# A change to a kernel

A Trainium2 kernel in raw Bass. Each change is traced through the code before it is run; then its result is given, and at the end why.

## The inputs

From the reference program:

~~~python
D_MODEL = 1024
BATCH = 1
SEQ = 128
DEPTH = 1
DEC_BATCH = 1
DEC_SEQ = 1024
PAST_LEN = 128
F32 = jnp.float32
GRID_W = 64
EPS = 1e-6
NEG = -1e30
M_HEADS = 4
M_WIDTH = D_MODEL // 2
M_DH = M_WIDTH // M_HEADS
M_CHUNK = 64
A_HEADS = 8
A_KV = 2
A_REP = A_HEADS // A_KV
A_DH = (D_MODEL // 2) // A_HEADS
WINDOW = 128
BLOCK = 128
ROPE_BASE = 10000.0
IN_SIZES = (M_WIDTH, M_WIDTH, M_WIDTH, M_WIDTH, 4 * M_HEADS, A_HEADS * A_DH, A_KV * A_DH, A_KV * A_DH)
IN_COLS = 4 * M_WIDTH + 4 * M_HEADS + (A_HEADS + 2 * A_KV) * A_DH
N_KEYS = 128
N_EXPERTS = N_KEYS * N_KEYS
P_HEADS = 8
P_DKEY = 256
P_HALF = P_DKEY // 2
P_TOPK = 16
P_TOKBLK = 128
kernel_name = 'hybrid_mlstm_swa_peer_diffusion_step'
_drawn_inputs = setup_inputs
def setup_inputs(seed: int = 0) -> dict:
    key = jax.random.key(seed)
    ks = jax.random.split(key, 28)
    def nrm(k, shape, s=1.0):
        return (s * jax.random.normal(k, shape)).astype(F32)
    gate_base = jnp.tile(jnp.repeat(jnp.array([0.0, 3.0], F32), M_HEADS), 2)
    return {
        'x_prompt': nrm(ks[0], (BATCH, SEQ, D_MODEL)),
        'x_sample': nrm(ks[1], (DEC_BATCH, DEC_SEQ, D_MODEL)),
        'c': nrm(ks[2], (DEC_BATCH, D_MODEL)),
        'cache_attn_k': nrm(ks[3], (DEC_BATCH, DEPTH, PAST_LEN, A_KV, A_DH)),
        'cache_attn_v': nrm(ks[4], (DEC_BATCH, DEPTH, PAST_LEN, A_KV, A_DH)),
        'state_mlstm_C': nrm(ks[5], (DEC_BATCH, DEPTH, 2, M_HEADS, M_DH, M_DH)),
        'state_mlstm_n': nrm(ks[6], (DEC_BATCH, DEPTH, 2, M_HEADS, M_DH)),
        'state_mlstm_m': nrm(ks[7], (DEC_BATCH, DEPTH, 2, M_HEADS)),
        'c_ctx': nrm(ks[8], (D_MODEL,)),
        'w_ada': nrm(ks[9], (DEPTH, D_MODEL, 6 * D_MODEL), D_MODEL ** -0.5),
        'b_ada': nrm(ks[10], (DEPTH, 6 * D_MODEL), 0.01),
        'norm1_g': 1.0 + nrm(ks[11], (DEPTH, D_MODEL), 0.05),
        'norm2_g': 1.0 + nrm(ks[12], (DEPTH, D_MODEL), 0.05),
        'w_in': nrm(ks[13], (DEPTH, D_MODEL, IN_COLS), D_MODEL ** -0.5),
        'b_gates': gate_base + nrm(ks[14], (DEPTH, 4 * M_HEADS), 0.5),
        'mh_norm_g': 1.0 + nrm(ks[15], (DEPTH, M_WIDTH), 0.05),
        'q_norm_g': 1.0 + nrm(ks[16], (DEPTH, A_DH), 0.05),
        'k_norm_g': 1.0 + nrm(ks[17], (DEPTH, A_DH), 0.05),
        'sink_logits': nrm(ks[18], (DEPTH, A_HEADS)),
        'w_out': nrm(ks[19], (DEPTH, D_MODEL, D_MODEL), D_MODEL ** -0.5),
        'peer_w_q': nrm(ks[20], (DEPTH, D_MODEL, P_HEADS * P_DKEY), D_MODEL ** -0.5),
        'peer_sub_a': nrm(ks[21], (DEPTH, N_KEYS, P_HALF), P_HALF ** -0.5),
        'peer_sub_b': nrm(ks[22], (DEPTH, N_KEYS, P_HALF), P_HALF ** -0.5),
        'peer_u': nrm(ks[23], (DEPTH, N_EXPERTS, D_MODEL), D_MODEL ** -0.5),
        'peer_v': nrm(ks[24], (DEPTH, N_EXPERTS, D_MODEL), P_HEADS ** -0.5),
    }
def setup_inputs(seed=0):
    import zlib
    import numpy as np
    out = dict(_drawn_inputs(seed))
    spreads = {}
    factors = {'state_mlstm_C': 5.638,
     'state_mlstm_n': 8.0,
     'state_mlstm_m': 8.0,
     'mh_norm_g': 3.198,
     'q_norm_g': 7.988,
     'sink_logits': 44.354}
    for name, (base, spread) in spreads.items():
        noise = np.random.default_rng([zlib.crc32(name.encode()), seed]).standard_normal(out[name].shape)
        drawn = base * np.exp(spread * noise) if base else spread * noise
        out[name] = __import__('jax').numpy.asarray(drawn.astype(out[name].dtype))
    for name, factor in factors.items():
        out[name] = (out[name] * factor).astype(out[name].dtype)
    return out
~~~

## The kernel

This version passes the check below. Parts that the changes do not touch are left out, as marked.

~~~python
from contextlib import ExitStack
from itertools import chain
import numpy as np
import concourse.bass as bass
from concourse import mybir
ALU = mybir.AluOpType
ACT = mybir.ActivationFunctionType
AX = mybir.AxisListType
F32 = mybir.dt.float32
U32 = mybir.dt.uint32
P = 128
D = 1024
KD = D // P
TILES = 9
COND = 2
MH, MW = 4, 512
AH, AKV, ADH = 8, 2, 64
QKH = AH + AKV
PH, TOPK = 8, 16
SLOTS = PH * TOPK
GROUP = 8
NSIDE = 2 * PH
ADA = 6 * D
IN_COLS = 4 * MW + QKH * ADH + AKV * ADH + 4 * MH
C_Q, C_K, C_V, C_O, C_A, C_R = (i * 512 for i in range(6))
REST = IN_COLS - C_R
EPS = 1e-6
NEG = -1e30
C1 = P + 1
NC = 2
TOKS = P // NC
SPAN = SLOTS // NC
# ... lines 33 to 35 left out
    def __init__(self, eng, sem, per=0, t=0, tick=None):
        self.eng, self.sem, self.base, self.k, self.tick = eng, sem, t * per, 0, tick
    def link(self, ins):
        self.k += 1
        ins.then_inc(self.sem, 1)
        self.eng.wait_ge(self.sem, self.base + self.k)
        if self.tick is not None:
            self.eng.sem_inc(self.tick, 1)
def conditioning(nc, g, io):
    CH = 512
    NCH = ADA // CH
    RING = 3
    with ExitStack() as ctx:
        def sb(name, shape, dt=F32):
            return ctx.enter_context(nc.sbuf_tensor(name, shape, dt))
        def sem(name):
            return ctx.enter_context(nc.semaphore(name))
# ... lines 53 to 63 left out
        acc = [ctx.enter_context(nc.psum_tensor(f"ada_acc{j}", [P, CH], F32)) for j in range(RING)]
        colT = ctx.enter_context(nc.psum_tensor("ada_colT", [P, 4, KD, COND], F32))
        rowB = [ctx.enter_context(nc.psum_tensor(f"ada_rowB{j}", [P, CH], F32)) for j in range(2)]
# ... lines 67 to 197 left out
def project_in(nc, g, io):
    with ExitStack() as ctx:
        def sb(name, shape, dt=F32):
            return ctx.enter_context(nc.sbuf_tensor(name, shape, dt))
        def sem(name):
            return ctx.enter_context(nc.semaphore(name))
        def psum(name):
            return ctx.enter_context(nc.psum_tensor(name, [P, 512], F32))
# ... lines 206 to 249 left out
        MID = 6
        with nc.Block() as block:
# ... lines 252 to 255 left out
                def load(t, first=False):
                    if not first:
                        sp.wait_ge(s_xT, t)
                    sp.dma_start(xn[:], io.x[t]).then_inc(s_x, 16)
                    if not first:
                        sp.wait_ge(s_rope, t)
                    sp.dma_start(trig[:], io.trig[t]).then_inc(s_trig, 16)
# ... lines 263 to 268 left out
                def tile(t):
                    pool.wait_ge(s_x, t * 16 + 16)
                    pool.tensor_tensor(xn[:], xn[:], g.rstd[:, bass.ds(t, 1)].to_broadcast([P, D]),
                                       ALU.mult).then_inc(s_xn, 1)
                    pool.wait_ge(s_normed, t + 1)
                    pool.sem_inc(g.s_tick, 1)
                    src = heads[:, 0:QKH * ADH].rearrange("p (h s c) -> p h s c", s=2, c=ADH // 4)
                    dst = turned[:].rearrange("p (h s c) -> p h s c", s=2, c=ADH // 4)
                    pool.tensor_copy(dst[:, :, 0, :], src[:, :, 1, :])
                    pool.tensor_copy(dst[:, :, 1, :], src[:, :, 0, :]).then_inc(s_swap, 1)
# ... lines 279 to 282 left out
            def _(pe):
                pe.wait_ge(g.s_w_in, 16 * KD)
                def tile(t, first=False):
# ... lines 286 to 293 left out
                    for b, (c0, n) in enumerate(((C_A, 512), (C_R, REST), (C_Q, 512), (C_K, 512), (C_V, 512), (C_O, 512))):
                        if b >= 3 or not first:
                            if b < 2:
                                pe.wait_ge(s_za, t * 4 - 2 + b)
# ... lines 298 to 368 left out
            def _(dve):
# ... lines 370 to 373 left out
                def tile(t, cnd, first=False):
# ... lines 375 to 382 left out
                    NQ = AH * ADH
                    NK = QKH * ADH
# ... lines 385 to 426 left out
def mlstm(nc, g, io):
    ROW = TILES * P
    with ExitStack() as ctx:
        def sb(name, shape, dt=F32):
            return ctx.enter_context(nc.sbuf_tensor(name, shape, dt))
        def sem(name):
            return ctx.enter_context(nc.semaphore(name))
        def psum(name, shape):
            return ctx.enter_context(nc.psum_tensor(name, shape, F32))
# ... lines 436 to 488 left out
        MID = 3
        with nc.Block() as block:
            def tiles(t):
                return (t, 0 if t == 0 else TILES - t)
            @block.sync
            def _(sp):
# ... lines 495 to 497 left out
                def load(t, first=False):
                    for d in range(2):
                        ti = tiles(t)[d]
                        if not first:
                            sp.wait_ge(s_o, t * 4 - 2 + 2 * d)
                            sp.wait_ge(s_gk, t * 2 - 1 + d)
                        sp.dma_start(qkT[d][:].rearrange("p h n -> p (h n)"), g.qkT_dram[ti]).then_inc(s_ld[d], 16)
                        sp.dma_start(kk[d][:].rearrange("p h n -> p (h n)"), g.kv_dram[ti, :, 0:MW]).then_inc(s_ld[d], 16)
                        sp.dma_start(v1[d][:, :, 0:P], g.kv_dram[ti, :, MW:2 * MW].rearrange("p (h n) -> p h n", h=MH)
                                     ).then_inc(s_ld[d], 16)
# ... lines 508 to 560 left out
                pool.memset(c_new[0][:], 0.0)
                pool.memset(c_new[1][:], 0.0).then_inc(s_ones, 1)
                pool.wait_ge(s_rows, 2)
                def step(t, first=False):
                    for d in range(2):
                        u = t * 2 + d
                        if not first:
                            pool.wait_ge(s_col, u - 1)
                        pool.tensor_copy(rfix[d][:], rows[d][:, tiles(t)[d] * P:tiles(t)[d] * P + P]).then_inc(s_r, 1)
                    for d in range(2):
                        u = t * 2 + d
                        pool.wait_ge(s_cols, u + 1)
                        pool.wait_ge(s_ld[d], t * 48 + 48)
                        if not first:
                            pool.wait_ge(s_c, u * 2 - 2)
                        pool.tensor_tensor(gk[d][:], kk[d][:], cols[d][:, 3, :].unsqueeze(2).to_broadcast([P, MH, P]),
                                           ALU.mult).then_inc(s_gk, 1)
                step(0, True)
                for t in range(1, TILES):
                    step(t)
            @block.tensor
            def _(pe):
                pe.wait_ge(s_ones, 1)
                pe.wait_ge(s_rows, 2)
                pe.wait_ge(s_in, 48)
                def step(t, state, first=False):
                    for d in range(2):
                        u = t * 2 + d
                        new = first and d == 0
                        ti = tiles(t)[d]
                        end = P - 1 if d == 0 else 0
                        pe.wait_ge(s_r, u + 1)
                        if not new:
                            pe.wait_ge(s_cols, u)
                        pe.transpose(misc[:, 0:P], rfix[d][:], g.ident[:])
                        for h in range(MH):
                            mm = pe.matmul(misc[:, P + h:P + h + 1], g.sel[:, h, :], inter[d][:, ti * P + end:ti * P + end + 1],
                                           start=True, stop=True)
                        mm.then_inc(s_col, 1)
                        if not new:
                            pe.wait_ge(s_e, u)
                        for h in range(MH):
                            pe.matmul(eP[:, h, :], g.sel[:, h, :], negM[d][:, ti * P:ti * P + P], start=(h == 0), stop=False)
                        mask = g.neg_after if d == 0 else g.neg_before
                        pe.matmul(eP[:].rearrange("p h n -> p (h n)"), g.ident[:], mask[:].rearrange("p h n -> p (h n)"),
                                  start=False, stop=True).then_inc(s_eP, 1)
                        pe.wait_ge(s_ld[d], t * 48 + 48)
                        if not new:
                            pe.wait_ge(s_s, u)
                        for h in range(MH):
                            mm = pe.matmul(qkP[:, h, :], qkT[d][:, MH + h, :], qkT[d][:, h, :], start=True, stop=True)
                        mm.then_inc(s_qk, 1)
                        if not first:
                            pe.wait_ge(s_cn, u * 4 - 4)
                        for p in range(2):
                            if not new:
                                pe.wait_ge(s_t, u * 2 - 1 + p)
                            for j in range(2):
                                h = 2 * p + j
                                mm = pe.matmul(iP[p][:, j, 0:C1], qkT[d][:, h, :], state[d][:, h, :], start=True, stop=True)
                            mm.then_inc(s_i, 1)
                        for p in range(2):
                            pe.wait_ge(s_gk, u + 1)
                            if not (new and p == 0):
                                pe.wait_ge(s_cn, u * 4 + 2 * p)
                            for j in range(2):
                                h = 2 * p + j
                                mm = pe.matmul(cP[:, j, 0:C1], gk[d][:, h, :], v1[d][:, h, :], start=True, stop=True)
                            mm.then_inc(s_c, 1)
                            pe.wait_ge(s_s, u + 1)
                            if not new:
                                pe.wait_ge(s_n, u * 2 - 1 + p)
                            for j in range(2):
                                h = 2 * p + j
                                mm = pe.matmul(oP[p][:, j, 0:C1], sT[d][:, h, :], v1[d][:, h, :], start=True, stop=True)
                            mm.then_inc(s_o, 1)
                step(0, c_new, True)
                for t in range(1, TILES):
                    step(t, c_run)
            @block.vector
            def _(dve):
                c = Count(dve, s_dve)
                c.link(dve.memset(mprev[0][:], NEG))
                for d in range(2):
                    lf = g.grow[2 * d + 1]
                    c.link(dve.scalar_tensor_tensor(cum[d][:], lf[:], -1.0, lf[:], ALU.mult, ALU.max))
                c.link(dve.memset(mprev[1][:], NEG))
                for d in range(2):
                    c.link(dve.memset(rows[d][:], 0.0))
                c.link(dve.memset(keep[:], 1.0))
                c.link(dve.memset(keep[:].rearrange("h (c n) -> h c n", n=P)[:, :, 0:1], 0.0))
                dve.wait_ge(s_in, 48)
                for d in range(2):
                    li, lf = g.grow[2 * d], g.grow[2 * d + 1]
                    end = P - 1 if d == 0 else 0
                    def run(a, lo, hi):
                        return a[:, lo:hi] if d == 0 else a[:, lo:hi][:, ::-1]
                    def chunks(a):
                        return a.rearrange("h (c n) -> h c n", n=P)
                    dve.wait_ge(s_ln, d + 1)
                    c.link(dve.scalar_tensor_tensor(lf[:], lf[:], 0.0, cum[d][:], ALU.min, ALU.subtract))
                    c.link(dve.tensor_tensor_scan(run(cum[d], 0, ROW), keep[:], run(lf, 0, ROW), 0.0,
                                                  ALU.mult, ALU.add))
                    c.link(dve.tensor_tensor_scan(run(mx[d], 0, P), run(lf, 0, P), run(li, 0, P), NEG, ALU.add, ALU.max))
                    c.link(dve.tensor_tensor_scan(run(mx[d], P, ROW), run(lf, P, ROW), run(li, P, ROW), m0[:, d:d + 1],
                                                  ALU.add, ALU.max))
                    seed = 1 if d == 0 else TILES - 1
                    c.link(dve.tensor_copy(mprev[d][:, seed:seed + 1], m0[:, d:d + 1]))
                    ends = chunks(mx[d][:])[:, :, end]
                    if d == 0:
                        c.link(dve.tensor_copy(mprev[d][:, 2:TILES], ends[:, 1:TILES - 1]))
                    else:
                        c.link(dve.tensor_copy(mprev[d][:, 1:TILES - 1], ends[:, 2:TILES]))
                    c.link(dve.tensor_tensor(rows[d][0:MH, :], li[:], cum[d][:], ALU.subtract))
                    c.link(dve.tensor_tensor(negM[d][:], cum[d][:], mx[d][:], ALU.subtract))
                    c.link(dve.tensor_tensor(chunks(inter[d][:]), chunks(negM[d][:]),
                                             mprev[d][:].unsqueeze(2).to_broadcast([MH, TILES, P]), ALU.add))
                    dve.tensor_copy(rows[d][32:32 + MH, :], inter[d][:])
                    dve.tensor_scalar(rows[d][64:64 + MH, :], mx[d][:], -1.0, None, ALU.mult)
                    last_negM = chunks(negM[d][:])[:, :, end:end + 1].to_broadcast([MH, TILES, P])
                    dve.tensor_tensor(chunks(rows[d][96:96 + MH, :]), chunks(rows[d][0:MH, :]), last_negM,
                                      ALU.add).then_inc(s_rows, 1)
                def step(t, state, first=False):
                    for d in range(2):
                        u = t * 2 + d
                        cc = Count(dve, s_mid, MID, u)
                        ti = tiles(t)[d]
                        dve.wait_ge(s_qk, u + 1)
                        dve.wait_ge(s_e, u + 1)
                        if not first:
                            dve.wait_ge(s_o, u * 2 - 2)
                        dve.tensor_tensor(sT[d][:], qkP[:], ew[d][:], ALU.mult).then_inc(s_s, 1)
                        for p in range(2):
                            dve.wait_ge(s_c, u * 2 + (p + 1))
                            dve.wait_ge(s_cols, u + 1)
                            for j in range(2):
                                h = 2 * p + j
                                dve.scalar_tensor_tensor(state[d][:, h, :], state[d][:, h, :], cols[d][:, 4, h:h + 1],
                                                         cP[:, j, 0:C1], ALU.mult, ALU.add).then_inc(s_cn, 1)
                            dve.wait_ge(s_t, u * 2 + (p + 1))
                            dve.wait_ge(s_o, u * 2 + (p + 1))
                            nv = num[d][:, 2 * p:2 * p + 2, :]
                            dve.tensor_tensor(nv, nv, oP[p][:, :, 0:C1], ALU.add).then_inc(s_n, 1)
                        dve.wait_ge(s_n, u * 2 + 2)
                        cc.link(dve.scalar_tensor_tensor(den[d][:], num[d][:, :, P], -1.0, num[d][:, :, P], ALU.mult, ALU.max))
                        cc.link(dve.tensor_tensor(den[d][:], den[d][:], cols[d][:, 2, :], ALU.max))
                        cc.link(dve.reciprocal(den[d][:], den[d][:]))
                        dve.tensor_tensor(h_dir[d][:, ti, :].rearrange("p (h n) -> p h n", h=MH), num[d][:, :, 0:P],
                                          den[d][:].unsqueeze(2).to_broadcast([P, MH, P]), ALU.mult).then_inc(s_h, 1)
                step(0, c_new, True)
                for t in range(1, TILES):
                    step(t, c_run)
def mix_and_experts(nc, g, io):
    GROUP = 8
    DEPTH = GROUP // NC
    PAIRS = SLOTS // NC
    SUBS = 19
    STEPS = 44
    NG = NSIDE // 4
    WQ = 2
    STREAMED = 4
    FILL = 8
    LOW = -3.0e38
    GATES = 2 * COND
    def due(t, r):
        return (t < 2 and r % 4 != 3) or t == 2
    def drive(begin, pair, end, mixer, route):
        subs = chain.from_iterable(mixer(t) for t in range(TILES))
        for _ in range(SUBS):
            next(subs)
        steps = route(0)
        for k in range(STEPS):
            next(steps, None)
            if k < 2 * SUBS:
                next(subs)
        for _ in steps:
            pass
        for t in range(TILES):
            begin(t)
            steps = route(t + 1) if t + 1 < TILES else iter(())
            for r in range(PAIRS):
                pair(t, r)
                next(steps, None)
                if due(t, r):
                    next(subs, None)
            for _ in steps:
                pass
            end(t)
    with ExitStack() as ctx:
        def sb(name, shape, dt=F32, **kw):
            return ctx.enter_context(nc.sbuf_tensor(name, shape, dt, **kw))
        def sem(name):
            return ctx.enter_context(nc.semaphore(name))
        def psum(name, shape=(P, 512)):
            return ctx.enter_context(nc.psum_tensor(name, list(shape), F32))
        ring = [sb(f"fx_ring{i}", [P, 2 * D]) for i in range(GROUP)]
        h2r = [sb(f"fx_h2_{i}", [P, D]) for i in range(NC)]
        xo = sb("fx_x1", [P, D])
        gate2 = sb("fx_gate2", [P, D])
        wsel = sb("fx_weighted_pick", [P, 2 * FILL, TOKS])
        pick = sb("fx_pick", [P, TOKS])
        dot = sb("fx_dot", [P, 2 * FILL])
        gelu = sb("fx_gelu", [P, 2 * FILL])
        eidx = [sb(f"fx_eidx{i}", [P, SLOTS], U32) for i in range(2)]
        gates = [sb(f"fx_gates{i}", [P, SLOTS]) for i in range(2)]
        subT = sb("rt_subT", [P, 2, P])
        hq2T = sb("rt_h2T", [P, KD, P])
        qT = [sb(f"rt_qT{i}", [P, 4, P]) for i in range(2)]
        sc = sb("rt_scores", [P, NSIDE, P])
        cand = sc[:].rearrange("p (h s) k -> p h (s k)", s=2)
        rest = sb("rt_rest", [P, 4, TOPK * TOPK])
        flat = rest[:].rearrange("p h k -> p (h k)")
        srest = flat[:, 0:4 * P].rearrange("p (h k) -> p h k", h=4)
        val = sb("rt_val", [P, NSIDE, TOPK])
        idx = sb("rt_idx", [P, NSIDE, TOPK], U32)
        idf = sb("rt_idf", [P, NSIDE, TOPK])
        top = sb("rt_top", [P, PH, TOPK])
        pos = sb("rt_pos", [P, PH, TOPK], U32)
        psel = sb("rt_pos_part", [P, 2, SLOTS], U32)
        pself = sb("rt_pos_partf", [P, 2, SLOTS])
        iota = sb("rt_iota", [P, TOPK])
        ab = sb("rt_ab", [P, 2, SLOTS])
        gsum = sb("rt_gsum", [P, PH])
        gex = sb("rt_gexp", [P, PH, TOPK])
        with ExitStack() as early:
            def esb(name, shape, dt=F32):
                return early.enter_context(nc.sbuf_tensor(name, shape, dt, side="right"))
            wq = [esb(f"rt_wq{i}", [P, KD, P]) for i in range(WQ)]
            w_out = esb("at_w_out", [P, KD, D])
            aq = esb("at_qT", [P, AH // 2, P])
            mask = esb("at_mask", [P, 4 * P])
            ckT = esb("at_cache_kT", [P, P])
            cv = esb("at_cache_v", [P, AKV * ADH])
            sink = esb("at_sink", [P, AH])
            mhg = esb("at_mh_g", [P, KD // 2])
            gate1 = esb("at_gate1", [P, D])
            s = [esb(f"at_s{i}", [P, 4 * P]) for i in range(2)]
            pT = [esb(f"at_pT{i}", [P, 4 * P]) for i in range(2)]
            mxs = esb("at_max", [P, AH])
            nmx = esb("at_negmax", [P, AH])
            rs = esb("at_sum", [P, AH])
            es = esb("at_sink_exp", [P, AH])
            hq = esb("at_h_square", [P, MW])
            sg = esb("at_sigmoid", [P, MW])
            hr = esb("at_hrms", [P, MH])
            mix = esb("at_mix", [P, D])
            mixT = esb("at_mixT", [P, KD, P])
            x1 = esb("at_x1", [P, D])
            xn = esb("at_xn", [P, D])
            ss = esb("at_ss", [P, 1])
        h2T = mixT
        h2 = xn
        hs = mix[:, 0:MW]
        w_q = sb("rt_w_q", [P, KD, 2 * D], side="right")
        acc = [psum(f"fx_acc{i}") for i in range(2)]
        ST = [psum(f"at_sP{i}") for i in range(2)]
        aP = psum("at_aP")
        qP = [psum(f"rt_qP{i}", (P, 4, P)) for i in range(2)]
        cP = psum("rt_cP", (P, 4, P))
        s_small = sem("fx_small_in")
        s_const = sem("fx_const_ready")
        s_wo = sem("at_w_out_in")
        s_wom = sem("at_w_out_scaled")
        s_g1 = sem("at_gate1_in")
        s_g2 = sem("fx_gate2_in")
        s_q = sem("at_q_in")
        s_mk = sem("at_mask_in")
        s_hl = sem("at_h_in")
        s_mo = sem("at_o_in")
        s_x = sem("at_x_in")
        s_sc = sem("at_scores_done")
        s_s = sem("at_s_ready")
        s_nm = sem("at_negmax_ready")
        s_p = sem("at_p_ready")
        s_pTp = sem("at_p_turned")
        s_pT = sem("at_pT_ready")
        s_pv = sem("at_pv_done")
        s_pool = sem("at_pool_chain")
        s_hs = sem("at_h_squared")
        s_hm = sem("at_h_meansq")
        s_hrt = sem("at_h_sqrt")
        s_sge = sem("at_gate_exp")
        s_hr = sem("at_h_rms_ready")
        s_mixm = sem("at_mix_mlstm")
        s_dif = sem("at_sink_diff")
        s_es = sem("at_sink_exp_done")
        s_mixa = sem("at_mix_attn")
        s_mT = sem("at_mix_turned")
        s_mTa = sem("at_mixT_act")
        s_mTd = sem("at_mixT_dve")
        s_wo_mm = sem("at_w_out_done")
        s_x1 = sem("at_x1_ready")
        s_sq = sem("at_x1_squared")
        s_ms = sem("at_x1_meansq")
        s_rt = sem("at_x1_sqrt")
        s_xn = sem("at_xn_ready")
        s_xT = sem("at_xn_turned")
        s_hTa = sem("at_h2T_act")
        s_hTd = sem("at_h2T_dve")
        s_h2p = sem("at_h2_turned")
        s_h2a = sem("at_h2_act")
        s_h2d = sem("at_h2_dve")
        s_x1o = sem("at_x1_stored")
        s_hTo = sem("at_h2T_stored")
        s_h2o = sem("at_h2_stored")
        s_att = sem("at_dve_chain")
        s_wq = [sem(f"rt_wq_in{i}") for i in range(WQ)]
        s_wqr = sem("rt_w_q_in")
        s_hT = sem("rt_h2T_in")
        s_qd = sem("rt_query_done")
        s_qT = sem("rt_qT_ready")
        s_c = sem("rt_scores_done")
        s_cs = sem("rt_scores_ready")
        s_mid = sem("rt_dve_chain")
        s_gd = sem("rt_gate_diff")
        s_ge = sem("rt_gate_exp")
        s_route = sem("rt_route_done")
        s_g = [sem(f"fx_fetched{i}") for i in range(GROUP)]
        s_h = sem("fx_h2_in")
        s_xi = sem("fx_x1_in")
        s_fill = sem("fx_gates_filled")
        s_dot = sem("fx_dot_ready")
        s_gelu = sem("fx_gelu_ready")
        s_diag = sem("fx_weights_ready")
        s_acc = sem("fx_pair_done")
        s_gated = sem("fx_gated")
        s_out = sem("fx_out_ready")
        s_st = sem("fx_stored")
        with nc.Block() as block:
            @block.sync
            def _(sp):
                def load_head(t):
                    if t:
                        sp.wait_ge(s_sc, t * AH)
                    sp.dma_start(aq[:].rearrange("p h n -> p (h n)"), g.aqT_dram[t]).then_inc(s_q, 16)
                    if t:
                        sp.wait_ge(s_mT, t)
                    sp.dma_start(hs, g.h_dram[0, t]).then_inc(s_hl, 16)
                    if t:
                        sp.wait_ge(s_hm, t)
                    sp.dma_start(hq[:], g.h_dram[1, t]).then_inc(s_hl, 16)
                    if t:
                        sp.wait_ge(s_mixm, t)
                    sp.dma_start(sg[:], g.kv_dram[t, :, 2 * MW:3 * MW]).then_inc(s_mo, 16)
                    if t in (0, 1, 2, TILES - 1):
                        if t:
                            sp.wait_ge(s_s, t * AH)
                        sp.dma_start(mask[:], io.att_mask[t]).then_inc(s_mk, 16)
                def mixer(t):
                    for k in range(SUBS):
                        if k == 11 and t + 1 < TILES:
                            load_head(t + 1)
                        if k == 15:
                            sp.wait_ge(s_x1, t * 2 + 2)
                            sp.dma_start(g.x1_dram[t], x1[:]).then_inc(s_x1o, 16)
                            if t == 0:
                                sp.dma_start(gate1[:], g.gate_dram[1]).then_inc(s_g1, 16)
                        if k == 17:
                            sp.wait_ge(s_hTa, t + 1)
                            sp.wait_ge(s_hTd, t + 1)
                            sp.dma_start(g.h2T_dram[t], h2T[:].rearrange("p k n -> p (k n)")).then_inc(s_hTo, 16)
                            if t + 1 < TILES:
                                sp.wait_ge(s_x1o, t * 16 + 16)
                                sp.wait_ge(s_xn, t + 1)
                                sp.dma_start(x1[:], io.x[t + 1]).then_inc(s_x, 16)
                        if k == 18:
                            sp.wait_ge(s_h2a, t + 1)
                            sp.wait_ge(s_h2d, t + 1)
                            sp.dma_start(g.h2_dram[t], h2[:]).then_inc(s_h2o, 16)
                        yield
                def chunk(m):
                    if m < NSIDE * STREAMED:
                        if m >= WQ:
                            sp.wait_ge(s_qd, m - WQ + 1)
                        i = m % NSIDE
                        src = io.w_q[:, i * P:(i + 1) * P].rearrange("(k p) n -> p k n", p=P)
                        sp.dma_start(wq[m % WQ][:], src).then_inc(s_wq[m % WQ], 16)
                def route(t):
                    if t:
                        sp.wait_ge(s_qd, t * NSIDE)
                    sp.wait_ge(s_hTo, t * 16 + 16)
                    sp.dma_start(hq2T[:].rearrange("p k n -> p (k n)"), g.h2T_dram[t]).then_inc(s_hT, 16)
                    for k in range(NSIDE):
                        chunk(t * NSIDE + k + WQ)
                        yield
                    if t == STREAMED - 1:
                        for _ in range(6):
                            yield
                        sp.wait_ge(s_qd, NSIDE * STREAMED)
                        sp.wait_ge(s_h2o, TILES * 16)
                        sp.wait_ge(s_hTo, TILES * 16)
                        sp.wait_ge(s_x1o, TILES * 16)
                        for k in range(KD):
                            sp.dma_start(w_q[:, k, :], io.w_q[k * P:(k + 1) * P, :]).then_inc(s_wqr, 16)
                def begin(t):
                    sp.wait_ge(s_h2o, t * 16 + 16)
                    if t:
                        sp.wait_ge(s_dot, t * SLOTS)
                    for cg in range(NC):
                        for half in range(NC):
                            sp.dma_start(h2r[cg][half * TOKS:(half + 1) * TOKS, :], g.h2_dram[t, cg * TOKS:(cg + 1) * TOKS, :]
                                         ).then_inc(s_h, 16)
                    if t:
                        sp.wait_ge(s_out, t)
                        sp.dma_start(io.y[t - 1], xo[:]).then_inc(s_st, 16)
                        if t == 1:
                            sp.dma_start(gate2[:], g.gate_dram[COND + 1]).then_inc(s_g2, 16)
                        sp.wait_ge(s_st, t * 16)
                    sp.wait_ge(s_x1o, t * 16 + 16)
                    sp.dma_start(xo[:], g.x1_dram[t]).then_inc(s_xi, 16)
                def pair(t, r):
                    pass
                def end(t):
                    if t == TILES - 1:
                        sp.wait_ge(s_out, TILES)
                        sp.dma_start(io.y[t], xo[:]).then_inc(s_st, 16)
                        sp.wait_ge(s_st, TILES * 16)
                for cg in range(AKV):
                    half = slice(cg * ADH, (cg + 1) * ADH)
                    sp.dma_start(ckT[half, :], io.cache_kT[half, cg, :]).then_inc(s_small, 16)
                sp.dma_start(cv[:], io.cache_v).then_inc(s_small, 16)
                sp.dma_start(sink[:], io.sink).then_inc(s_small, 16)
                load_head(0)
                sp.dma_start(mhg[:], io.mh_g[0:1, :].rearrange("o (k p) -> p (o k)", p=P),
                             allow_slow_non_contiguous=True).then_inc(s_small, 16)
                sp.dma_start(x1[:], io.x[0]).then_inc(s_x, 16)
                sp.dma_start(gate1[:], g.gate_dram[0]).then_inc(s_g1, 16)
                for k in range(KD):
                    sp.dma_start(w_out[:, k, :], io.w_out[k * P:(k + 1) * P, :]).then_inc(s_wo, 16)
                sp.dma_start(subT[:], io.subT).then_inc(s_small, 16)
                sp.dma_start(gate2[:], g.gate_dram[COND]).then_inc(s_g2, 16)
                for m in range(WQ):
                    chunk(m)
                drive(begin, pair, end, mixer, route)
            @block.gpsimd
            def _(pool):
                c = Count(pool, s_pool)
                def mixer(t):
                    for k in range(SUBS):
                        if k == 3:
                            pool.wait_ge(s_hl, t * 32 + 32)
                            c.link(pool.tensor_tensor(hs, hs, hq[:], ALU.add))
                            pool.tensor_tensor(hq[:], hs, hs, ALU.mult).then_inc(s_hs, 1)
                        if k == 10:
                            pool.wait_ge(s_hr, t + 1)
                            hv = hs.rearrange("p (h n) -> p h n", h=MH)
                            c.link(pool.tensor_tensor(hv, hv, hr[:].unsqueeze(2).to_broadcast([P, MH, P]), ALU.mult))
                            pool.tensor_tensor(hs, hs, sg[:], ALU.mult).then_inc(s_mixm, 1)
                        yield
                def route(t):
                    return iter(())
                def begin(t):
                    pool.wait_ge(s_route, t + 1)
                def pair(t, r):
                    n = t * PAIRS + r
                    if n >= DEPTH:
                        pool.wait_ge(s_acc, n - DEPTH + 1)
                    for cg in range(NC):
                        i = r * NC + cg
                        j = i % GROUP
                        pool.indirect_dma_start(out=ring[j][:], out_offset=None, in_=io.uv,
                                                in_offset=bass.IndirectOffsetOnAxis(ap=eidx[t % 2][:, i:i + 1], axis=0),
                                                ).then_inc(s_g[j], 16)
                def end(t):
                    pass
                pool.iota(iota[:], pattern=[[1, TOPK]], base=0, channel_multiplier=0,
                          allow_small_or_imprecise_dtypes=True).then_inc(s_const, 1)
                drive(begin, pair, end, mixer, route)
            @block.tensor
            def _(pe):
                def mixer(t):
                    def score(h):
                        if h < 2 and t:
                            pe.wait_ge((s_h2d, s_h2a)[h], t)
                        if h >= 2:
                            pe.wait_ge(s_pT, t * AH + (h - 1))
                        grp = h // (AH // AKV)
                        half = slice(grp * ADH, (grp + 1) * ADH)
                        lhs = aq[half, h % (AH // AKV), :]
                        pe.matmul(ST[h % 2][:, 0:P], lhs, ckT[half, :], start=True, stop=True)
                        pe.matmul(ST[h % 2][:, P:4 * P], lhs, g.akT[half, t * P:t * P + 3 * P],
                                  start=True, stop=True).then_inc(s_sc, 1)
                    def turn(h):
                        pe.wait_ge(s_p, t * AH + (h + 1))
                        for j in range(4):
                            mm = pe.transpose(ST[h % 2][:, j * P:(j + 1) * P], s[h % 2][:, j * P:(j + 1) * P], g.ident[:])
                        mm.then_inc(s_pTp, 1)
                    def values(h):
                        pe.wait_ge(s_pT, t * AH + (h + 1))
                        if t and h == 0:
                            pe.wait_ge(s_mixa, t)
                        c0 = (h // (AH // AKV)) * ADH
                        for j in range(4):
                            rhs = cv[:, c0:c0 + ADH] if j == 0 else g.av[:, t + (j - 1), c0:c0 + ADH]
                            mm = pe.matmul(aP[:, h * ADH:(h + 1) * ADH], pT[h % 2][:, j * P:(j + 1) * P], rhs,
                                           start=(j == 0), stop=(j == 3))
                        mm.then_inc(s_pv, 1)
                    if t == 0:
                        pe.wait_ge(s_small, 96)
                    pe.wait_ge(s_q, t * 16 + 16)
                    score(0)
                    score(1)
                    yield
                    for i in range(4):
                        turn(2 * i)
                        turn(2 * i + 1)
                        values(2 * i)
                        yield
                        values(2 * i + 1)
                        if i < 3:
                            score(2 * i + 2)
                            score(2 * i + 3)
                        yield
                    yield
                    pe.wait_ge(s_mixm, t + 1)
                    pe.wait_ge(s_mixa, t + 1)
                    for k in range(KD):
                        mm = pe.transpose(ST[k // 4][:, (k % 4) * P:(k % 4 + 1) * P], mix[:, k * P:(k + 1) * P], g.ident[:])
                    mm.then_inc(s_mT, 1)
                    yield
                    pe.wait_ge(s_wom, 1)
                    pe.wait_ge(s_mTd, t + 1)
                    pe.wait_ge(s_mTa, t + 1)
                    for half in range(2):
                        for k in range(KD):
                            mm = pe.matmul(ST[half][:], mixT[:, k, :], w_out[:, k, half * 512:(half + 1) * 512],
                                           start=(k == 0), stop=(k == KD - 1))
                            if k == 3:
                                yield
                        mm.then_inc(s_wo_mm, 1)
                        yield
                    yield
                    yield
                    pe.wait_ge(s_xn, t + 1)
                    for k in range(KD):
                        mm = pe.transpose(ST[k // 4][:, (k % 4) * P:(k % 4 + 1) * P], xn[:, k * P:(k + 1) * P], g.ident[:])
                    mm.then_inc(s_xT, 1)
                    yield
                    pe.wait_ge(s_hTa, t + 1)
                    pe.wait_ge(s_hTd, t + 1)
                    for k in range(KD):
                        mm = pe.transpose(ST[k // 4][:, (k % 4) * P:(k % 4 + 1) * P], h2T[:, k, :], g.ident[:])
                    mm.then_inc(s_h2p, 1)
                    yield
                def route(t):
                    for k in range(STEPS):
                        if k < NSIDE:
                            b, j = k // 4, k % 4
                            m = t * NSIDE + k
                            if j == 0 and t * NG + b >= 2:
                                pe.wait_ge(s_qT, t * NG + b - 1)
                            if k == 0:
                                pe.wait_ge(s_hT, t * 16 + 16)
                            if t < STREAMED:
                                pe.wait_ge(s_wq[m % WQ], 16 * (m // WQ + 1))
                            else:
                                pe.wait_ge(s_wqr, 16 * KD)
                            for kk in range(KD):
                                lhs = wq[m % WQ][:, kk, :] if t < STREAMED else w_q[:, kk, k * P:(k + 1) * P]
                                mm = pe.matmul(qP[b % 2][:, j, :], lhs, hq2T[:, kk, :], start=(kk == 0), stop=(kk == KD - 1))
                            mm.then_inc(s_qd, 1)
                        b = (k - 7) // 4
                        if (k - 7) % 4 == 0 and 0 <= b < NG:
                            pe.wait_ge(s_qT, t * NG + (b + 1))
                            if t * NG + b:
# ... lines 1126 to 1130 left out
                def begin(t):
                    if t:
                        pe.wait_ge(s_gated, t * 2)
                def pair(t, r):
                    pe.wait_ge(s_diag, t * PAIRS + r + 1)
                    for b in range(2):
                        for cg in range(NC):
                            i = r * NC + cg
                            mm = pe.matmul(acc[b][cg * TOKS:(cg + 1) * TOKS, :], wsel[:, i % (2 * FILL), :],
                                           ring[i % GROUP][:, D + b * 512:D + (b + 1) * 512],
                                           start=(r == 0), stop=(r == PAIRS - 1))
                    mm.then_inc(s_acc, 1)
                def end(t):
                    pass
# ... lines 1145 to 1147 left out
            def _(act):
                def mixer(t):
                    cnd = min(t, 1)
                    act.wait_ge(s_mo, t * 16 + 16)
                    act.activation(sg[:], sg[:], ACT.Exp, scale=-1.0).then_inc(s_sge, 1)
                    yield
                    for i in range(4):
                        for h in (2 * i, 2 * i + 1):
                            act.wait_ge(s_nm, t * AH + (h + 1))
                            act.activation(s[h % 2][:], s[h % 2][:], ACT.Exp, bias=nmx[:, h:h + 1],
                                           accum_out=rs[:, h:h + 1]).then_inc(s_p, 1)
                        if i == 3:
                            act.wait_ge(s_dif, t + 1)
                            act.activation(es[:], es[:], ACT.Exp).then_inc(s_es, 1)
                        for h in (2 * i, 2 * i + 1):
                            act.wait_ge(s_pTp, t * AH + (h + 1))
                            if t * AH + h >= 2:
                                act.wait_ge(s_pv, t * AH + (h - 1))
                            act.activation(pT[h % 2][:], ST[h % 2][:], ACT.Copy).then_inc(s_pT, 1)
                            if i == 2 and h == 5:
                                act.wait_ge(s_hm, t + 1)
                                act.activation(hr[:], hr[:], ACT.Sqrt).then_inc(s_hrt, 1)
                            yield
                    yield
                    act.wait_ge(s_mT, t + 1)
                    if t:
                        act.wait_ge(s_hTo, t * 16)
                    act.activation(mixT[:, 4:8, :].rearrange("p k n -> p (k n)"), ST[1][:], ACT.Copy).then_inc(s_mTa, 1)
                    yield
                    yield
                    yield
                    yield
                    act.wait_ge(s_x1, t * 2 + 2)
                    act.activation(xn[:], x1[:], ACT.Square, accum_out=ss[:]).then_inc(s_sq, 1)
                    yield
                    act.wait_ge(s_ms, t + 1)
                    act.activation(ss[:], ss[:], ACT.Sqrt).then_inc(s_rt, 1)
                    yield
                    yield
                    act.wait_ge(s_xT, t + 1)
                    for k in range(4, KD):
                        last = act.activation(h2T[:, k, :], ST[1][:, (k - 4) * P:(k - 3) * P], ACT.Identity,
                                              bias=g.shift[:, 1, k, cnd:cnd + 1], scale=g.scale[:, 1, k, cnd:cnd + 1])
                    last.then_inc(s_hTa, 1)
                    yield
                    act.wait_ge(s_h2p, t + 1)
                    act.activation(h2[:, 512:D], ST[1][:], ACT.Copy).then_inc(s_h2a, 1)
                    yield
                def route(t):
                    for k in range(STEPS):
                        b = k // 4 - 1
                        if k % 4 == 0 and 0 <= b < NG:
                            act.wait_ge(s_qd, t * NSIDE + 4 * b + 4)
                            if t * NG + b >= 2:
                                act.wait_ge(s_c, t * NG + b - 1)
                            act.activation(qT[b % 2][:], qP[b % 2][:], ACT.Copy).then_inc(s_qT, 1)
                        b = k // 4 - 2
                        if k % 4 == 0 and 0 <= b < NG:
                            act.wait_ge(s_c, t * NG + (b + 1))
                            if t:
# ... lines 1208 to 1213 left out
                def begin(t):
                    pass
                def pair(t, r):
                    n = t * PAIRS + r
                    sl = slice((NC * r) % (2 * FILL), (NC * r) % (2 * FILL) + NC)
                    act.wait_ge(s_dot, (n + 1) * NC)
                    act.activation(gelu[:, sl], dot[:, sl], ACT.Gelu_apprx_tanh).then_inc(s_gelu, 1)
                    act.wait_ge(s_fill, n * NC // FILL + 1)
                    act.wait_ge(s_gelu, n + 1)
                    for i in range(sl.start, sl.stop):
                        last = act.activation(wsel[:, i, :], wsel[:, i, :], ACT.Copy, scale=gelu[:, i:i + 1])
                    last.then_inc(s_diag, 1)
                def end(t):
                    pass
                drive(begin, pair, end, mixer, route)
            @block.vector
            def _(dve):
# ... lines 1231 to 1235 left out
                    def scored(h):
                        dve.wait_ge(s_sc, t * AH + (h + 1))
                        if t * AH + h >= 2:
                            dve.wait_ge(s_pTp, t * AH + (h - 1))
                        dve.tensor_tensor_reduce(out=s[h % 2][:], in0=ST[h % 2][:], in1=mask[:], scale=float(ADH) ** -0.5,
                                                 scalar=sink[:, h:h + 1], op0=ALU.add, op1=ALU.max,
                                                 accum_out=mxs[:, h:h + 1]).then_inc(s_s, 1)
                        dve.wait_ge(s_s, t * AH + (h + 1))
                        dve.tensor_scalar(nmx[:, h:h + 1], mxs[:, h:h + 1], -1.0, None, ALU.mult).then_inc(s_nm, 1)
# ... lines 1245 to 1337 left out
                def route(t):
# ... lines 1339 to 1360 left out
                    HH = PH // 2
# ... lines 1362 to 1381 left out
                    HS = PH // NC
# ... lines 1383 to 1391 left out
                def begin(t):
                    dve.wait_ge(s_h, (t + 1) * 16 * NC * NC)
# ... lines 1394 to 1410 left out
                def end(t):
                    dve.wait_ge(s_acc, (t + 1) * PAIRS)
                    dve.wait_ge(s_xi, t * 16 + 16)
                    dve.wait_ge(s_g2, 16 + 16 * min(t, 1))
                    for b in range(2):
                        hc = slice(b * 512, (b + 1) * 512)
                        dve.tensor_tensor(flat[:, hc], acc[b][:], gate2[:, hc], ALU.mult).then_inc(s_gated, 1)
                    dve.wait_ge(s_gated, t * 2 + 2)
                    dve.tensor_tensor(xo[:], xo[:], flat, ALU.add).then_inc(s_out, 1)
# ... lines 1420 to 1427 left out
def program(nc, tensors):
# ... lines 1429 to 1454 left out
    with ctx:
        def sb(name, shape, dt=F32):
            return ctx.enter_context(nc.sbuf_tensor(name, shape, dt))
        def dram(name, shape):
            return nc.dram_tensor(name, shape, F32, kind="Internal").ap()
# ... lines 1460 to 1464 left out
        g.s_w_in = ctx.enter_context(nc.semaphore("w_in_in"))
        g.s_tick = ctx.enter_context(nc.semaphore("tick"))
        g.s_new_kv = ctx.enter_context(nc.semaphore("new_kv_ready"))
# ... lines 1468 to 1475 left out
        with ExitStack() as mixers:
            def msb(name, shape, dt=F32):
                return mixers.enter_context(nc.sbuf_tensor(name, shape, dt))
            g.akT = msb("att_kT", [P, (TILES + 2) * P])
            g.av = msb("att_v", [P, TILES + 2, AKV * ADH])
            with ExitStack() as state:
                def ssb(name, shape, dt=F32):
                    return state.enter_context(nc.sbuf_tensor(name, shape, dt))
# ... lines 1484 to 1487 left out
                with ExitStack() as weights:
                    g.w_in = weights.enter_context(nc.sbuf_tensor("w_in", [P, KD, IN_COLS], F32, side="right"))
# ... lines 1490 to 1494 left out
def layout(inputs):
    A = {k: np.asarray(v) for k, v in inputs.items()}
    def spread(a, n=P):
        return np.broadcast_to(a, (n,) + a.shape)
    def cols(a):
        return a.reshape(a.shape[0], KD, P).transpose(2, 0, 1)
    GRID_W = 64
    T = (TILES - 1) * P
# ... lines 1503 to 1526 left out
    return {
# ... lines 1528 to 1534 left out
        "head_norm": spread(np.concatenate([np.tile(A["q_norm_g"][0], AH), np.tile(A["k_norm_g"][0], AKV)])),
# ... lines 1536 to 1548 left out
OUTS = {
# ... lines 1550 to 1554 left out
def kernel(**inputs):
# ... lines 1556 to 1559 left out
    for name, a in layout(inputs).items():
        a = np.ascontiguousarray(a)
        arrays[f"arg_{name}"] = a
        tensors[name] = nc.dram_tensor(f"arg_{name}", a.shape, mybir.dt.from_np(a.dtype), kind="ExternalInput").ap()
    for name, shape in OUTS.items():
        tensors[name] = nc.dram_tensor(f"result_{name}", shape, F32, kind="ExternalOutput").ap()
# ... lines 1566 to 1569 left out
    cn = cn.transpose(0, 2, 1, 3)[None, None]
    return (y[0][None], y[1:].reshape(1, (TILES - 1) * P, D),
            kv[:, :half].reshape(1, 1, P, AKV, ADH), kv[:, half:].reshape(1, 1, P, AKV, ADH),
            np.ascontiguousarray(cn[..., :P]), np.ascontiguousarray(cn[..., P]), m[..., 0].reshape(1, 1, 2, MH))
~~~

## The check

Each version is built for the chip and then run in the instruction-level simulator with its race detector on. The run must end, and the outputs must be finite and agree with the reference within bounds. A version can fail by a data race, a semaphore race, a deadlock, NaN or inf, wrong values, a read of memory that it has not written, or a refusal by the build. The simulator fills memory that was never written with NaN and refuses most reads of bytes that still belong to an earlier tile. The race detector takes semaphore waits and drains, with what follows from them, as order. Queue order serves between TensorE's matmuls and transposes, except in the row-tile case below; on another engine it does not order a compute instruction's write after an earlier compute instruction's read, whatever the distance. It also counts as data races, when nothing orders them, two engines on one PSUM bank and 32-partition quadrant, reads included; two matmuls from different row tiles of one tiling mode into one bank and quadrant; and two Pool instructions in which different Q7 cores both read or both write the same 16 partitions, the cores being counted from each operand's start partition. A wait on an engine's compute instruction covers its earlier compute instructions. Most reads of SBUF or PSUM bytes last written under another tensor's name are refused, padding included.

## Change 1, to the kernel above

~~~diff
--- before.py
+++ after.py
@@ -718,12 +718,12 @@
     STEPS = 44
     NG = NSIDE // 4
     WQ = 2
-    STREAMED = 4
+    STREAMED = 3
     FILL = 8
     LOW = -3.0e38
     GATES = 2 * COND
     def due(t, r):
-        return (t < 2 and r % 4 != 3) or t == 2
+        return t < 2
     def drive(begin, pair, end, mixer, route):
         subs = chain.from_iterable(mixer(t) for t in range(TILES))
         for _ in range(SUBS):
~~~

### Trace

1. Hunk, first line: `STREAMED` goes from 4 to 3. It touches `chunk` (which m are streamed into `wq`), the tile whose SP `route` loads resident `w_q`, the `t < STREAMED` choice in PE `route`, and the waits on `s_qd`, `s_h2o`, `s_hTo`, `s_x1o`.
 Hunk, second line: `due` goes from `(t < 2 and r % 4 != 3) or t == 2` to `t < 2`. It moves mixer sub-steps among the `pair` steps on every engine that calls `drive`. No shape, tensor or semaphore is added.

2. Mixer budget. `subs` holds TILES * SUBS = 9 * 19 = 171 steps. The prologue takes 19, then `if k < 2 * SUBS` takes 38, giving 57, so tiles 0 to 2 are emitted. 114 remain.
 Old: t=0 gives 48 (105), t=1 gives 48 (153), and t=2 gives the last 18 at r=0..17.
 New: t=0 gives 64 (121), and t=1 gives the last 50 at r=0..49. Is any mixer step dropped? No: 128 available slots exceed 114, and `next(subs, None)` absorbs the surplus.

3. Streamed weights. `chunk(m)` issues while `m < NSIDE * STREAMED`, now m < 48. The prologue issues m = 0, 1; `route(t)` issues t*16+k+2. `route(0)` issues 2..17, `route(1)` 18..33, and `route(2)` 34..47, with its k=14, 15 issuing nothing. PE uses `wq[m % WQ]` for `t < STREAMED`, that is m = 0..47, with waits `16 * (m // WQ + 1)` up to 16*24 = 384. Each of the two semaphores gets 24 loads. Counts agree.

4. PE on tile 3 now takes `pe.wait_ge(s_wqr, 16 * KD)` = 128. SP adds 8 * 16 = 128. This count also agrees, provided SP reaches the loads.

5. Where does SP reach them? Under `if t == STREAMED - 1`, in `route(2)`. `drive` creates it with `steps = route(t + 1)` at t=1. In each r the order is `pair`, `next(steps, None)`, then `next(subs, None)`.
 r=0..15 consume the 16 yields after `chunk`. r=16..21 consume `for _ in range(6): yield`. At r=22, the 23rd call, SP emits
 `sp.wait_ge(s_qd, NSIDE * STREAMED)` = 48,
 `sp.wait_ge(s_h2o, TILES * 16)` = 144, and the same 144 for `s_hTo` and `s_x1o`.

6. Which mixer steps has SP emitted by then? Before t=1 there are 121. At t=1, r=0..21 each give one more, so 143. Step 143 = 7 * 19 + 10: tiles 0 to 6 are whole, and tile 7 has k=0..9.
 The only increments of these semaphores are SP's own DMAs:
 `sp.dma_start(g.x1_dram[t], x1[:]).then_inc(s_x1o, 16)` at k == 15,
 `sp.dma_start(g.h2T_dram[t], ...).then_inc(s_hTo, 16)` at k == 17,
 `sp.dma_start(g.h2_dram[t], h2[:]).then_inc(s_h2o, 16)` at k == 18.
 With seven tiles issued, each can reach 7 * 16 = 112. Tiles 7 and 8 are issued only by later `next(subs)` calls, behind the wait in SP's program.

7. Could another engine lift `s_h2o` to 144? Its printed increment is SP's, and the omitted regions lie outside the printed SP block. The Trainium skill's page on DMA says a semaphore wait happens on the issuing sequencer before dispatch, so SP is held at that wait and does not issue the stores that follow. Old code for contrast: `route(3)` ran during t=2, its wait came at r=22, and the last mixer step at r=17, so all nine stores preceded the wait.

8. Is the first wait, `s_qd` >= 48, satisfiable? PE `route(2)` issues its 16 query groups at t=1, r=0..15, with chunks to m=47 issued by SP before r=14. PE's pair steps need fetched rows and `s_diag`, neither gated by the blocked SP instruction on printed lines. Even if this wait were the one that stuck, SP would still be blocked; if it passes, SP stops at 112 < 144.

9. Does the stall spread? `load_head(8)` sits at tile 7's k == 11, behind the wait, so PE waits at `pe.wait_ge(s_q, t * 16 + 16)` for tile 8 without end. `begin(2)` on SP is also behind it, so DVE's wait on `s_h` for tile 2 never ends.

10. Remaining place: do the protected bytes get overwritten early? `w_q` and the `early` tensors share the right side of SBUF, so loading `w_q` during live mixer tiles would clobber `mix`, `x1` and others. The 144 waits prevent that by never passing. The hazard becomes a hang and not a race. DVE's shared scratch under the denser `due` lies in omitted lines; nothing printed shows a conflict there.

11. Weighing: the self-wait on SP is independent of timing, since it follows from the emission order on one queue. Nothing printed gives an earlier certain fault, and space and operands are unchanged. The forecast is a deadlock: SP waits at t=1, r=22 for nine stores of which it has issued seven.

Verdict before the run: it deadlocks (chance of passing: 2 in 100).

### Result

The version deadlocked.

~~~text
DeadlockException: Deadlock detected!
simulate(): machine quiescent with 10 timeline(s) still parked — deadlock:
  Core 0: SP waits for an instruction of its own.
  The program has branches, so an instruction said to be still to come may never run.
  Core 0: SP is stuck at I-3034 (EventSemaphore, just before kernel.py:954): at_h2_stored (Sem223) is 112 and must be >= 144. SP I-3063 (DMACopy, kernel.py:929) would add 16, but comes 20 instructions after this wait, on the same engine; 1 more instruction would add to it.
  Core 0: PL is stuck at I-3929 (TensorTensor, kernel.py:1002): at_h_in (Sem186) is 256 and must be >= 288. SP I-3046 (DMACopy, kernel.py:898) would add 16, but comes 10 instructions after I-3034, where SP is stuck; 1 more instruction would add to it.
  Core 0: PE is stuck at I-9513 (EventSemaphore, just before kernel.py:1040): at_q_in (Sem184) is 128 and must be >= 144. SP I-3044 (DMACopy, kernel.py:895) would add 16, but comes 9 instructions after I-3034, where SP is stuck.
  Core 0: ACT is stuck at I-14237 (Activation, kernel.py:1152): at_o_in (Sem187) is 128 and must be >= 144. SP I-3050 (DMACopy, kernel.py:904) would add 16, but comes 1
~~~

## Trying a fix

Steps 5 and 6 found it: SP's wait for `at_h2_stored` >= 144 stands at 112 because tiles 7 and 8 are stored behind it. The repair must move it past the last mixer step, r=49: 34 filler yields after 16 chunk yields give r=50.

~~~diff
--- before.py
+++ after.py
@@ -945,5 +945,5 @@
                         yield
                     if t == STREAMED - 1:
-                        for _ in range(6):
+                        for _ in range(34):
                             yield
                         sp.wait_ge(s_qd, NSIDE * STREAMED)
~~~

Mixer steps reach 121 after t=0 and 171 at t=1, r=49, so at r=50 SP has issued nine stores and 144 is reachable. The 51st call still falls within 64 pairs, before PE asks for `s_wqr` at t=2. Operands, totals and space stay unchanged. The risk is a second fault in left-out DVE lines under the denser `due`, where mixer and route steps meet differently; the order of waits otherwise matches the working version, which outweighs it. Chance of passing: 88 in 100.

The patched version passed the check.

The run confirms that the wait is reachable and that no second fault shows under the denser `due`; it was not run on a chip. The patch cures the fault with its full counts. The load of `w_q` comes 28 pairs later than in the failing version, leaving 14 pairs before tile 3's first query. By the printed order, SP's `end(t)` at t=1 would also do (not run). The run does not show that 34 is the least count.

## Why change 1 failed

A wait at the issuing sequencer cannot be met by stores that come after it in the same program. Before the change, `route(3)` ran during t=2, where mixer steps ended at r=17, ahead of the wait at r=22.

A chip would hang too: the Trainium skill's page on DMA puts semaphore waits on the issuing sequencer before dispatch (not run).

The trace in hindsight. The forecast was right, and steps 5 to 7 decided it; recounting confirms their numbers.

The message settles step 8's doubt: SP is stuck after the `s_qd` wait, so that one passed. It also bears out step 9's starved PE. Step 9's account of DVE is wrong, though: every mixer step is emitted by t=1, r=49, so DVE's mixer for tile 8 already waits on `s_mk`, whose fourth load is in `load_head(8)` behind SP's wait, and its wait on `s_h` for tile 2 is never reached. Step 6's "only increments" was safe for printed lines alone, as step 7 partly allowed; the message names one SP store still to come and counts one more without naming its engine.

Step 10's "would clobber `mix`, `x1`" rests on a guess about placement. If right-side tensors stack in declaration order without padding, 62,656 bytes come before `mix`, and the 65,536 of `w_q` would end inside it, short of `x1`. The patched version keeps all the waits that guard these bytes.

To carry over. When a change moves a wait, or the increments it counts, in interleaved generators, count the increments that the same engine has already emitted at that call; any that come later in its own program can never satisfy the wait.
